# A change to a kernel

A Trainium2 kernel in raw Bass. Each change is traced through the code before it is run; then its result is given, and at the end why.

## The inputs

From the reference program:

~~~python
D_MODEL = 1024
BATCH = 1
SEQ = 128
DEPTH = 2
DEC_BATCH = 1
DEC_SEQ = 128
PAST_LEN = 128
GRID_W = 64
HEAD_DIM = 64
ROPE_THETA = 10000.0
ROPE_FREQS = HEAD_DIM // 4
Q_BLOCK = 128
RMS_EPS = 1e-6
N_EVEN = (DEPTH + 1) // 2
N_ODD = DEPTH // 2
A_Q_HEADS = 8
A_KV_HEADS = 2
A_GROUP = A_Q_HEADS // A_KV_HEADS
B_HEADS = 4
B_V_DIM = 2 * HEAD_DIM
A_Q_W = A_Q_HEADS * HEAD_DIM
A_KV_W = A_KV_HEADS * HEAD_DIM
B_QK_W = B_HEADS * 2 * HEAD_DIM
B_V_W = B_HEADS * B_V_DIM
AB_IN = A_Q_W + 2 * A_KV_W + 2 * B_QK_W + B_V_W
AB_OUT = A_Q_W + B_V_W
AB_SPLITS = (A_Q_W, A_Q_W + A_KV_W, A_Q_W + 2 * A_KV_W, A_Q_W + 2 * A_KV_W + B_QK_W,
             A_Q_W + 2 * A_KV_W + 2 * B_QK_W)
C_HEADS = 16
C_WIDTH = C_HEADS * HEAD_DIM
NA_ROWS = 8
NA_COLS = 16
N_EXPERTS = 16
N_GROUPS = 4
EXPERTS_PER_GROUP = N_EXPERTS // N_GROUPS
TOP_K = 2
D_EXPERT = 1024
kernel_name = 'hybrid_diffusion_prefix_step'
F32 = jnp.float32
~~~

The reference program's inputs, by name, type and shape:

~~~text
x_prompt: float32 [1, 128, 1024]
x_sample: float32 [1, 128, 1024]
cache_a_k: float32 [1, 1, 128, 2, 64]
cache_a_v: float32 [1, 1, 128, 2, 64]
cache_b_k: float32 [1, 1, 128, 4, 2, 64]
cache_b_v: float32 [1, 1, 128, 4, 128]
cache_c_k: float32 [1, 1, 128, 16, 64]
cache_c_v: float32 [1, 1, 128, 16, 64]
c: float32 [1, 1024]
c_ctx: float32 [1024]
w_mod: float32 [2, 1024, 6144]
b_mod: float32 [2, 6144]
norm_mix: float32 [2, 1024]
norm_ffn: float32 [2, 1024]
w_in_ab: float32 [1, 1024, 2304]
w_out_ab: float32 [1, 1024, 1024]
a_q_norm: float32 [1, 64]
a_k_norm: float32 [1, 64]
b_q_norm: float32 [1, 64]
b_k_norm: float32 [1, 64]
lam_q1: float32 [1, 64]
lam_k1: float32 [1, 64]
lam_q2: float32 [1, 64]
lam_k2: float32 [1, 64]
b_subln: float32 [1, 128]
w_in_c: float32 [1, 1024, 3072]
w_out_c: float32 [1, 1024, 1024]
c_q_norm: float32 [1, 64]
c_k_norm: float32 [1, 64]
c_rpb: float32 [1, 16, 15, 31]
w_router: float32 [1024, 16]
b_router: float32 [16]
w_gate: float32 [2, 16, 1024, 1024]
w_up: float32 [2, 16, 1024, 1024]
w_down: float32 [2, 16, 1024, 1024]
~~~

## The kernel

This version passes the check below. Parts that the changes do not touch are left out, as marked.

~~~python
import numpy as np
import concourse.bass as bass
from concourse import mybir
from contextlib import ExitStack
F32 = mybir.dt.float32
I32 = mybir.dt.int32
ALU = mybir.AluOpType
ACT = mybir.ActivationFunctionType
AX = mybir.AxisListType
D = 1024
P = 128
DC = D // P
TT = 2
LAYERS = 2
HD = 64
GRID_W = 64
EPS = 1e-6
SCALE = HD ** -0.5
# ... lines 19 to 21 left out
NE, NG, EG = 16, 4, 4
# ... lines 23 to 25 left out
UC = 512
SLOTS = 6
CAP = 64
ROUNDS_MAX = TT * P // CAP
PAIRS = NE // 2
MOE_UNITS = 12
GC = 4 * UC
# ... lines 33 to 39 stand in the diff
    CONST[_name] = (_at, _n)
    _at += _n
NCONST = _at
NFIRST = CONST["upper"][0]
def constants():
    c = np.zeros((P, NCONST), np.float32)
    def block(name):
        at, n = CONST[name]
        return c[:, at:at + n]
    row, lane = np.arange(P)[:, None], np.arange(P)[None, :]
    block("ident")[:] = row == lane
    block("upper")[:] = row < lane
    block("ones")[:] = 1.0
# ... lines 53 to 59 stand in the diff
    block("rev8")[:] = (row == back[None, :]) / SCALE
    col = np.arange(P) % GRID_W
    first = np.clip(col - NA_COLS // 2, 0, GRID_W - NA_COLS)
    inside = (col[None, :] >= first[:, None]) & (col[None, :] < first[:, None] + NA_COLS)
    block("negrev")[:] = np.where(inside, 0.0, MASKED * SCALE)[back, :]
    block("low4")[:] = (np.arange(4)[None, :] < np.arange(4)[:, None]).reshape(1, 16)
    freq = 10000.0 ** (-np.arange(16, dtype=np.float32) / np.float32(16))
    for half, pos in enumerate((np.arange(P) // GRID_W, np.arange(P) % GRID_W)):
        angle = pos.astype(np.float32)[:, None] * freq.astype(np.float32)[None, :]
        for part, sign in ((0, -1.0), (1, 1.0)):
            at = half * 32 + part * 16
            block("cos")[:, at:at + 16] = np.cos(angle)
            block("ssin")[:, at:at + 16] = sign * np.sin(angle)
    block("before")[:] = -1.0 - CAP * np.repeat(np.arange(ROUNDS_MAX), NE)[None, :]
    block("thr")[:] = CAP * np.arange(1, ROUNDS_MAX)[None, :]
# ... lines 75 to 84 left out
BATCHES = 4
TURNS = 2 * BATCHES
ORDER = {0: (2, 3, 0, 1), 1: (0, 1, 2, 3)}
def turn(l, j):
    return (1 if j < BATCHES else 0), ORDER[l][j % BATCHES]
FILL = {
# ... lines 91 to 113 stand in the diff
        return []
    if kind == "in":
        return [("qkv", l) + rest]
    if kind == "T":
        return [("T", l, rest[0], i) for i in range(2 + K_JOBS[l, rest[0]])]
    if kind == "hT":
        return [("hT", l) + rest + (h,) for h in range(2)]
    if kind == "rt":
        return [("rt", l, rest[0])] + [("hk", l, rest[0], h) for h in range(2)]
    return [(kind, l) + rest]
def dense_units(l):
    return ([("mod", 0, 0, k) for k in range(4) if l == 0] + [("in", l, u) for u in range(IN_UNITS[l])]
            + [("mod", l, g, k) for g in (1, 2) for k in range(4)] + [("out", l, u) for u in range(2)]
            + [("mod", 1, 0, k) for k in range(4) if l == 0])
EMPTIED_BY = {"vecT": "dve", "bT": "dve", "modT": "dve", "T": "act", "S": "act", "PT": "act",
              "O": "dve", "oT": "act", "gb": "act", "wo": "dve", "hk": "act", "rt": "act", "pos": "dve"}
# ... lines 130 to 133 left out
def psum_jobs():
    names = [("vecT",), ("bT",)]
    for l in range(LAYERS):
        def add(*items):
            for item in items:
                names.extend(banks_of(l, item))
        add(("modT", 0), ("hT", 0, 1), ("in", 0, 1), ("hT", 0, 0), ("in", 1, 1), ("in", 2, 1), ("in", 3, 1))
        add(*FILL[l]["head"])
        add(("T", 1))
        add(*FILL[l]["keys"])
        for j in range(2):
            add(*[("S",) + turn(l, j) + (e,) for e in range(2)])
        add(*FILL[l]["scores"])
        for j in range(TURNS):
            t, b = turn(l, j)
# ... lines 149 to 158 stand in the diff
        if kind == "hT":
            return ("act", "dve")[name[4]]
        if kind == "qkv":
            l, u, t = name[1:]
# ... lines 163 to 165 left out
def build(nc, a):
    ctx = ExitStack()
    with ctx:
        def sb(name, shape, dt=F32):
            return ctx.enter_context(nc.sbuf_tensor(name, shape, dt))
        def sem(name):
            return ctx.enter_context(nc.semaphore(name))
# ... lines 173 to 176 left out
        x = sb("x", [P, TT, D])
        hT = sb("hT", [P, DC, TT * P])
        work = sb("work", [P, 15360])
        const = sb("const", [P, NCONST])
        gates = sb("gates", [P, LAYERS, UC])
        gbuf = sb("gbuf", [P, 4, UC])
        tmp = sb("tmp", [P, 2, UC])
        m4 = sb("m4", [P, UC])
# ... lines 185 to 207 left out
        chosen = sb("chosen", [P, TT, NE])
# ... lines 209 to 219 left out
        def K(name):
            at, n = CONST[name]
            return const[:, at:at + n]
# ... lines 223 to 235 left out
        def oT(l, t, c, n=1):
# ... lines 237 to 251 left out
        filled = sem("bank_filled")
# ... lines 253 to 257 left out
        ld_first, ld_const, ld_vec, ld_gb, ld_small, ld_router = (
            sem(n) for n in ("ld_first_const", "ld_const", "ld_vec", "ld_gate_bias", "ld_small", "ld_router"))
        ld_x = [sem(f"ld_x{t}") for t in range(TT)]
# ... lines 261 to 268 left out
        mod_used, mod_emptied, mod_ready, gates_taken = (
            sem(n) for n in ("mod_used", "mod_emptied", "mod_ready", "gates_taken"))
# ... lines 271 to 274 left out
        logit_max, mask_ready, rounds_ready = (sem(n) for n in ("logit_max", "mask_ready", "rounds_ready"))
# ... lines 276 to 288 left out
        number = {name: k for k, (name, _) in enumerate(jobs)}
# ... lines 290 to 320 left out
        def bank_of(name):
            return bank[1 + number[name] % 7]
# ... lines 323 to 336 left out
        block = ctx.enter_context(nc.Block())
        @block.sync
        def _(sp):
# ... lines 340 to 347 left out
            def experts(l):
# ... lines 349 to 372 left out
                sp.wait_ge(filled, fill(("S", l) + turn(l, TURNS - 1) + (1,)))
                load_ahead(0)
                sp.wait_ge(filled, fill(("wo", l, 1, 1)))
# ... lines 376 to 396 left out
            for g in range(N0):
# ... lines 398 to 403 left out
                if g == SLOTS - 1:
                    sp.dma_start(const[:, NFIRST:], a["tables"][:, NFIRST:]).then_inc(ld_const, 16)
# ... lines 406 to 418 left out
        def _(pool):
            pool.memset(cond[:, :, :], 0.0).then_inc(cleared, 1)
            pool.memset(gates[:, :, :], 0.0).then_inc(cleared, 1)
            def power(*which):
                v = powers[which]
                pool.wait_ge(power_asked, list(powers).index(which) + 1)
                pool.tensor_tensor(v, v, K("mhalf")[:, 0:v.shape[1]], ALU.pow).then_inc(power_taken, 1)
# ... lines 426 to 448 left out
            for l in range(LAYERS):
                if l == 1:
                    power("norm", 1, 0, 1)
                    power("norm", 1, 0, 0)
                    pool.wait_ge(filled, fill(("qkv", 1, 1, 1)))
# ... lines 454 to 478 left out
        def _(pe):
            order = iter(range(len(jobs)))
            def bank_free(name):
                k = number[name]
                assert k == next(order), name
                if k >= 7 and k not in after_loop:
                    pe.wait_ge(*emptied_by(jobs[k - 7][0]))
                return bank_of(name)
# ... lines 487 to 491 left out
            def transposes(name, parts):
                b = bank_free(name)
                for i, src in enumerate(parts):
                    ins = pe.transpose(b[:, i * P:(i + 1) * P], src, K("ident"))
                ins.then_inc(filled, 1)
            def mod(l, group, k):
                w = rows2[arrived(("mod", l, group, k))]
                if k == 0 and 3 * l + group:
                    pe.wait_ge(mod_emptied, 3 * l + group)
                for r in range(2):
                    for j in range(4):
                        rows, cols = slice(32 * j, 32 * j + 32), w[:, r, :]
                        if 2 * group + j // 2 in (2, 5):
                            out, cols = sums_bank[rows, :], cols[:, UC * j:UC * (j + 1)]
                        else:
                            out = sums_bank[rows, :].rearrange("m (p c) -> m p c", c=4)
                            cols = cols[:, D * (j // 2):D * (j // 2 + 1)].rearrange("p (q c) -> p q c", c=8)[:, :, 4 * (j % 2):4 * (j % 2) + 4]
                        ins = pe.matmul(out, cond[:, 2 * k + r, :], cols, start=(k, r) == (0, 0), stop=(k, r) == (3, 1),
                                        tile_position=(0, 32 * j))
                ins.then_inc(mod_used, 1)
            def mod_transposed(l, group):
# ... lines 513 to 519 stand in the diff
                for h in range(2):
                    transposes(("hT", l, kind, t, h), [channels(xn(kind, t), 4 * h + i) for i in range(4)])
            def project(l, u, t):
                w = ring[arrived(("in", l, u))]
                n = unit_cols(("in", l, u))
                b = bank_free(("qkv", l, u, t))
                for h in range(2):
                    pe.wait_ge(*emptied_by(("hT", l, 0, t, h)))
                for c in range(DC):
                    ins = pe.matmul(b[:, 0:n], hT[:, c, t * P:(t + 1) * P], w[:, c, 0:n], start=c == 0, stop=c == DC - 1)
                ins.then_inc(filled, 1)
            def gate_rows(l, kind, u, t):
                i, b = 4 * kind + 2 * u + t, bank_free(("gb", l, kind, u, t))
                pe.wait_ge(ld_const, 16)
                pe.wait_ge(ld_gb, 128)
                pe.wait_ge(gates_taken, 2 * l + kind + 1)
                pe.matmul(b[:, :], K("selg")[:, i:i + 1].to_broadcast([P, P]), gates[:, l, :], start=True, stop=True).then_inc(filled, 1)
            def out_project(l, u, t):
                w = ring[arrived(("out", l, u))]
                b = bank_free(("wo", l, u, t))
                pe.wait_ge(*emptied_by(("O", l, t, ORDER[l][-1])))
                if l == 0:
                    pe.wait_ge(*emptied_by(("oT", 0, t)))
                for c in range(DC):
                    ins = pe.matmul(b[:, :], oT(l, t, c), w[:, c, :], start=c == 0, stop=c == DC - 1)
                ins.then_inc(filled, 1)
            def outputs_transposed(l, t):
                pe.wait_ge(o_ready, 2 - t)
                transposes(("oT", l, t), [qkv[t][:, 768 + i * P:768 + (i + 1) * P] for i in range(4)])
            def heads_transposed(l, t):
# ... lines 550 to 565 left out
            def scores(l, j):
                t, b = turn(l, j)
                if j % BATCHES == 0:
                    for i in range(2 + K_JOBS[l, t]):
                        pe.wait_ge(*emptied_by(("T", l, t, i)))
                nk = P * (1 + t)
                biased = (l, t) == (1, 1)
                if biased and j == 0:
                    pe.wait_ge(ld_const, 16)
                    pe.wait_ge(bias_masked, 1)
                banks = [bank_free(("S", l, t, b, e)) for e in range(2)]
                for i in range(2):
                    for e in range(2):
# ... lines 579 to 583 left out
                        if i == 1 and not biased:
                            ins.then_inc(filled, 1)
                    for e in range(2) if biased else ():
                        ins = pe.matmul(banks[e][:, i * nk + P:(i + 1) * nk], K("rev8"), bias[:, 4 * b + 2 * i + e, :],
                                        start=False, stop=True)
                        if i == 1:
                            ins.then_inc(filled, 1)
            def probs_transposed(l, j):
                t, b = turn(l, j)
                pe.wait_ge(shared, l * TURNS + j + 1)
# ... lines 594 to 598 left out
            def values(l, j):
# ... lines 600 to 614 left out
                elif l == 0:
                    for kc in range(1 + t):
                        for e in range(2):
                            ins = pe.matmul(ob[64 * e:64 * e + 64, 0:2 * P], keys(kc, 640 + HD * b, 128 + HD * b, HD),
                                            pt[:, 4 * kc + 2 * e:4 * kc + 2 * e + 2, :], start=kc == 0, stop=kc == t,
                                            tile_position=(0, 64 * e))
                else:
                    for i in range(2):
                        for kc in range(1 + t):
                            for e in range(2):
                                at = HD * (4 * b + 2 * i + e)
                                ins = pe.matmul(ob[64 * e:64 * e + 64, i * P:(i + 1) * P], keys(kc, 2 * C_W + at, C_W + at, HD),
                                                pt[:, 4 * kc + 2 * e + i, :], start=kc == 0, stop=kc == t,
                                                tile_position=(0, 64 * e))
                ins.then_inc(filled, 1)
            def logits(l, t):
                for h in range(2):
                    pe.wait_ge(*emptied_by(("hT", l, 1, t, h)))
                pe.wait_ge(ld_router, 32)
                b = bank_free(("rt", l, t))
                for c in range(DC):
                    ins = pe.matmul(b[:, 0:NE], hT[:, c, t * P:(t + 1) * P], wr[:, c, :], start=c == 0, stop=c == DC - 1)
# ... lines 637 to 647 stand in the diff
                meanwhile(l, "keys")
                scores(l, 0)
                scores(l, 1)
                meanwhile(l, "scores")
                for j in range(TURNS):
# ... lines 653 to 669 stand in the diff
                    pe.wait_ge(m["picked"], n + 1)
                    for h in range(2):
                        if not first:
                            pe.wait_ge(m["gate_taken"], 2 * n + h - 1)
                        for c in range(4):
                            for t in range(TT):
# ... lines 676 to 756 left out
            for name, rows in ((("vecT",), vecs), (("bT",), bvec)):
                n, b = rows.shape[0], bank_free(name)
                for c in range(DC):
                    ins = pe.transpose(b[:, c * n:(c + 1) * n], channels(rows, c), K("ident")[0:n, 0:n])
                ins.then_inc(filled, 1)
            pe.wait_ge(cond_ready, 1)
            for k in range(4):
                mod(0, 0, k)
            for l in range(LAYERS):
                if l == 1:
                    pe.wait_ge(M[0]["y_added"], r_end * (4 * PAIRS) + 4)
                mod_transposed(l, 0)
                norm(l, 0, 1)
                project(l, 0, 1)
                norm(l, 0, 0)
# ... lines 772 to 794 stand in the diff
            def mod(l, group):
                g = 3 * l + group
                act.wait_ge(mod_used, 4 * g + 4)
                if g:
                    act.wait_ge(filled, fill(("modT",) + divmod(g - 1, 3)))
                    act.wait_ge(gates_taken, 2 * l + max(group - 1, 0))
                act.activation(m4[:, :], sums_bank[:, :], ACT.Copy).then_inc(mod_emptied, 1)
            def norm(l, kind, t):
                done = 4 * (2 * l + kind)
                act.wait_ge(*((ld_x[t], 16) if done == 0 else (x_ready, done - t * (1 + kind))))
                act.activation(xn(kind, t), x[:, t, :], ACT.Square, accum_out=ss[:, t:t + 1]).then_inc(ssq_ready, 1)
            def modulate(l, kind, t):
                act.wait_ge(mod_ready, 2 * l + kind + 1)
                name = ("hT", l, kind, t, 0)
                act.wait_ge(filled, fill(name))
                for c in range(4):
                    ins = act.activation(hT[:, c, t * P:(t + 1) * P], bank_of(name)[:, c * P:(c + 1) * P], ACT.Identity,
                                         bias=modc[:, l, 2 * kind, t, c:c + 1], scale=modc[:, l, 2 * kind + 1, t, c:c + 1])
                ins.then_inc(emptied["act"], 1)
            def router(l, t):
                name = ("rt", l, t)
                act.wait_ge(logit_max, TT * l + 2 - t)
                act.activation(sco[:, t, :], bank_of(name)[:, 0:NE], ACT.Exp, bias=st2[:, t:t + 1],
                               accum_out=st2[:, 2 + t:3 + t]).then_inc(emptied["act"], 1)
                act.wait_ge(out_kv[l], 64 if l == 0 else 32)
                for h in range(2):
                    name = ("hk", l, t, h)
                    act.wait_ge(filled, fill(name))
                    act.activation(htok(t)[:, h * UC:(h + 1) * UC], bank_of(name)[:, :], ACT.Copy).then_inc(emptied["act"], 1)
            def project(l, u, t):
                name, n, m = ("qkv", l, u, t), unit_cols(("in", l, u)), squared_cols(l, u)
                b = bank_of(name)
                act.wait_ge(filled, fill(name))
# ... lines 828 to 834 left out
            def heads_transposed(l, t):
                own = P * t
                for i in range(2 + K_JOBS[l, t]):
                    name = ("T", l, t, i)
                    act.wait_ge(filled, fill(name))
# ... lines 840 to 856 left out
            def exps(l, j):
                t, b = turn(l, j)
                nk = P * (1 + t)
                act.wait_ge(max_ready, l * TURNS + j + 1)
                if j >= 2:
                    pt, pb = turn(l, j - 2)
                    act.wait_ge(filled, fill(("PT", l, pt, pb, pt_jobs(l, pt, pb) - 1)))
# ... lines 864 to 869 left out
            def probs_transposed(l, j):
# ... lines 871 to 873 left out
                for k in range(pt_jobs(l, t, b)):
                    name = ("PT", l, t, b, k)
                    act.wait_ge(filled, fill(name))
# ... lines 877 to 879 left out
            def outputs_transposed(l, t):
                act.wait_ge(filled, fill(("oT", 0, t)))
                act.activation(oT(0, t, 4, 4), bank_of(("oT", 0, t))[:, :], ACT.Copy).then_inc(emptied["act"], 1)
            def spread_gate(l, kind, u, t):
                name = ("gb", l, kind, u, t)
                act.wait_ge(filled, fill(name))
# ... lines 886 to 889 left out
                act.activation(gbuf[:, 2 * t + u, :], bank_of(name)[:, :], ACT.Copy).then_inc(emptied["act"], 1)
            def meanwhile(l, point):
                for item in FILL[l].get(point, []):
                    if item[0] == "in" and engine_of[("qkv", l) + item[1:]] == "act" or item[0] == "in" and squared_cols(l, item[1]):
                        project(l, *item[1:])
                    elif item[0] == "modT":
                        mod(l, item[1])
                    elif item[0] in ("gb", "oT", "hT", "T"):
                        {"gb": spread_gate, "oT": outputs_transposed, "hT": modulate, "T": heads_transposed}[item[0]](l, *item[1:])
            def attention(l):
                meanwhile(l, "head")
                heads_transposed(l, 1)
                meanwhile(l, "keys")
                exps(l, 0)
                exps(l, 1)
                meanwhile(l, "scores")
                for j in range(TURNS):
                    probs_transposed(l, j)
                    if j == 6:
# ... lines 909 to 915 stand in the diff
                    for h in range(2):
                        act.wait_ge(m["gathered"], 2 * n + h + 1)
                        act.activation(hgT[:, 4 * h:4 * h + 4, :], bank[h][:, :].rearrange("p (c s) -> p c s", c=4),
                                       ACT.Copy).then_inc(m["hg_ready"], 1)
# ... lines 920 to 948 left out
            for l in range(LAYERS):
                norm(l, 0, 1)
                norm(l, 0, 0)
                if l == 0:
                    mod(0, 0)
                modulate(l, 0, 1)
                project(l, 0, 1)
                modulate(l, 0, 0)
                for u in range(1, 4):
                    project(l, u, 1)
                if l == 0:
# ... lines 960 to 967 stand in the diff
                router(l, 0)
                if l == 0:
                    mod(1, 0)
                spread_gate(l, 1, 0, 0)
                spread_gate(l, 1, 1, 0)
                experts(l)
        @block.vector
        def _(dve):
# ... lines 976 to 980 left out
            def ask(which, n):
                v = powers[which]
                dve.tensor_scalar(v, v, 1.0 / n, EPS, ALU.mult, ALU.add).then_inc(power_asked, 1)
            def taken(which):
                dve.wait_ge(power_taken, list(powers).index(which) + 1)
# ... lines 986 to 992 stand in the diff
                    ins = dve.tensor_tensor(modc[:, l, v4, :, :].rearrange("p t (j c) -> p t j c", j=2), columns[:, :, j:j + 2, :],
                                            bT[:, 48 * l + 8 * v:48 * l + 8 * v + 8].rearrange("p (j c) -> p j c", j=2).unsqueeze(1).to_broadcast([P, TT, 2, 4]),
                                            ALU.add)
                ins.then_inc(emptied["dve"], 1)
                for v in (2, 5):
                    if v // 2 == group:
                        for u in range(2):
                            j = 2 * (v % 2) + u
                            ins = dve.tensor_copy(gates[32 * j:32 * j + 2, l, :], m4[32 * j:32 * j + 2, :])
                        ins.then_inc(gates_taken, 1)
                if group != 1:
                    dve.wait_ge(*emptied_by(name))
                    dst, g0 = modc[:, l, 1 if group == 0 else 3, :, :], 16 + 8 * group + 8 * l
                    dve.scalar_tensor_tensor(out=dst, in0=dst, scalar=1.0, in1=vT[:, g0:g0 + 8].unsqueeze(1).to_broadcast([P, TT, DC]),
                                             op0=ALU.add, op1=ALU.mult).then_inc(mod_ready, 1)
            def norm_asked(l, kind, t):
                dve.wait_ge(ssq_ready, 2 * (2 * l + kind) + 2 - t)
                ask(("norm", l, kind, t), D)
            def normed_rows(l, kind, t):
                taken(("norm", l, kind, t))
                dve.tensor_scalar(xn(kind, t), x[:, t, :], ss[:, t:t + 1], None, ALU.mult).then_inc(xn_ready, 1)
            def modulate(l, kind, t):
                dve.wait_ge(mod_ready, 2 * l + kind + 1)
                name = ("hT", l, kind, t, 1)
                dve.wait_ge(filled, fill(name))
                for c in range(4):
                    ins = dve.tensor_scalar(hT[:, 4 + c, t * P:(t + 1) * P], bank_of(name)[:, c * P:(c + 1) * P],
                                            modc[:, l, 2 * kind + 1, t, 4 + c:5 + c], modc[:, l, 2 * kind, t, 4 + c:5 + c],
                                            ALU.mult, ALU.add)
                ins.then_inc(emptied["dve"], 1)
            def largest_logit(l, t):
                name = ("rt", l, t)
                dve.wait_ge(filled, fill(name))
                then(dve.tensor_reduce(st2[:, t:t + 1], bank_of(name)[:, 0:NE], AX.X, ALU.max))
                dve.tensor_scalar(st2[:, t:t + 1], st2[:, t:t + 1], -1.0, None, ALU.mult).then_inc(logit_max, 1)
            def project(l, u, t):
                name, n, m = ("qkv", l, u, t), unit_cols(("in", l, u)), squared_cols(l, u)
                if m:
                    dve.wait_ge(squares, squares_of(name))
                    at = 32 * t + u * (UC // HD)
                    dve.tensor_reduce(hss[:, at:at + m // HD], bank_of(name)[:, 0:m].rearrange("p (h d) -> p h d", d=HD),
                                      AX.X, ALU.add).then_inc(emptied["dve"], 1)
                elif t == 1:
                    dve.wait_ge(filled, fill(name))
                    dve.tensor_copy(qkv[1][:, u * UC:u * UC + n], bank_of(name)[:, 0:n]).then_inc(emptied["dve"], 1)
# ... lines 1038 to 1056 left out
            def rotate():
                dve.wait_ge(ld_const, 16)
# ... lines 1059 to 1073 left out
            def mask_bias():
                dve.wait_ge(ld_const, 16)
                dve.wait_ge(ld_bias, 64)
                dve.tensor_tensor(bias, bias, K("negrev").unsqueeze(1).to_broadcast([P, 16, P]), ALU.add).then_inc(bias_masked, 1)
            def maxima(l, j):
# ... lines 1079 to 1082 left out
                for e in range(2):
                    name = ("S", l, t, b, e)
                    dve.wait_ge(filled, fill(name))
# ... lines 1086 to 1106 left out
            def outputs(l, j):
                t, b = turn(l, j)
                name = ("O", l, t, b)
                dve.wait_ge(filled, fill(name))
                at = 768 + 256 * (b - 2)
                dst = qkv[t][:, at:at + 256] if l == 0 and b >= 2 else oT(l, t, 2 * b, 2)
                dve.tensor_copy(dst, bank_of(name)[:, 0:256]).then_inc(emptied["dve"], 1)
            def sub_asked(t):
                v = qkv[t][:, 768:1280].rearrange("p (h d) -> p h d", h=4)
                w = qkv[t][:, 0:512].rearrange("p (h d) -> p h d", h=4)
                dve.wait_ge(*emptied_by(("O", 0, t, 3)))
                then(dve.tensor_tensor(w, v, v, ALU.mult))
                then(dve.tensor_reduce(powers["sub", 0, t], w, AX.X, ALU.add))
                ask(("sub", 0, t), 2 * HD)
            def sub_norm(t):
                v = qkv[t][:, 768:1280].rearrange("p (h d) -> p h d", h=4)
                taken(("sub", 0, t))
                then(dve.tensor_tensor(v, v, powers["sub", 0, t].unsqueeze(2).to_broadcast([P, 4, 2 * HD]), ALU.mult))
                dve.tensor_tensor(v, v, subg[:, :].unsqueeze(1).to_broadcast([P, 4, 2 * HD]), ALU.mult).then_inc(o_ready, 1)
            def out_project(l, u, t):
                name, k, cols = ("wo", l, u, t), 2 * t + u, slice(u * UC, (u + 1) * UC)
                dve.wait_ge(*emptied_by(("gb", l, 0, u, t)))
                dve.wait_ge(filled, fill(name))
                dve.tensor_tensor(tmp[:, k % 2, :], bank_of(name)[:, :], gbuf[:, k, :], ALU.mult).then_inc(emptied["dve"], 1)
                dve.wait_ge(*emptied_by(name))
                dve.tensor_tensor(x[:, t, cols], x[:, t, cols], tmp[:, k % 2, :], ALU.add).then_inc(x_ready, 1)
            def meanwhile(l, point):
                for item in FILL[l].get(point, []):
                    if item[0] in ("in", "modT", "wo", "hT"):
                        {"in": project, "modT": mod, "wo": out_project, "hT": modulate}[item[0]](l, *item[1:])
            def attention(l):
                meanwhile(l, "head")
                if l == 1:
                    mask_bias()
                meanwhile(l, "keys")
# ... lines 1142 to 1144 left out
                meanwhile(l, "scores")
                qk_asked(l, 0)
                for j in range(TURNS):
                    if j + 1 < TURNS:
                        shares(l, j + 1)
                    if j == 6:
                        norm_asked(l, 1, 1)
                    if j + 2 < TURNS:
                        maxima(l, j + 2)
# ... lines 1154 to 1166 stand in the diff
                others = v.unsqueeze(2).to_broadcast([P, groups, width, width])
                n = groups * width * width
                more = cmp[:, 0:n].rearrange("p (g i j) -> p g i j", i=width, j=width)
                same = cmq[:, 0:n].rearrange("p (g i j) -> p g i j", i=width, j=width)
                dve.tensor_tensor(more, others, mine, ALU.is_gt)
                then(dve.tensor_tensor(same, others, mine, ALU.is_equal))
                low = K("low4").rearrange("p (i j) -> p i j", i=4).unsqueeze(1).to_broadcast([P, groups, width, width])
                then(dve.tensor_tensor(same, same, low, ALU.mult))
                then(dve.tensor_tensor(more, more, same, ALU.add))
                then(dve.tensor_reduce(out.rearrange("p (g i) -> p g i", i=width), more, AX.X, ALU.add))
            def router(l):
                flat = lambda v: v[:, :, :].rearrange("p t e -> p (t e)")
                per_token = lambda v: v.unsqueeze(2).to_broadcast([P, TT, NE])
                for t in range(TT):
                    dve.wait_ge(*emptied_by(("rt", l, t)))
                then(dve.reciprocal(st2[:, 2:4], st2[:, 2:4]))
                then(dve.tensor_tensor(sco[:, :, :], sco[:, :, :], per_token(st2[:, 2:4]), ALU.mult))
                then(dve.tensor_tensor(sel[:, :, :], sco[:, :, :], br[:, :].unsqueeze(1).to_broadcast([P, TT, NE]), ALU.add))
                dve.wait_ge(ld_const, 16)
                beaten(flat(top), flat(sel), TT * NG, EG)
                then(dve.tensor_scalar(flat(top), flat(top), float(EG - 2), None, ALU.is_lt))
                then(dve.tensor_tensor(flat(chosen), flat(sel), flat(top), ALU.mult))
                then(dve.tensor_reduce(gsum[:, :], flat(chosen).rearrange("p (g i) -> p g i", i=EG), AX.X, ALU.add))
                beaten(cnt8[:, :], gsum[:, :], TT, NG)
                then(dve.tensor_scalar(cnt8[:, :], cnt8[:, :], 0.0, None, ALU.is_equal))
                dve.tensor_tensor(flat(chosen).rearrange("p (g i) -> p g i", i=EG), flat(top).rearrange("p (g i) -> p g i", i=EG),
                                  cnt8[:, :].unsqueeze(2).to_broadcast([P, TT * NG, EG]), ALU.mult).then_inc(mask_ready, 1)
                dve.wait_ge(mask_ready, l + 1)
                then(dve.tensor_tensor(gate[:, :, :], sco[:, :, :], chosen[:, :, :], ALU.mult))
                then(dve.tensor_reduce(st2[:, 2:4], gate[:, :, :], AX.X, ALU.add))
                then(dve.reciprocal(st2[:, 2:4], st2[:, 2:4]))
                then(dve.tensor_tensor(gate[:, :, :], gate[:, :, :], per_token(st2[:, 2:4]), ALU.mult))
                by_rounds = lambda v: v.unsqueeze(1).to_broadcast([P, ROUNDS_MAX, NE])
                table = lambda v, t: v[:, t, 0:ROUNDS_MAX * NE].rearrange("p (r e) -> p r e", e=NE)
                dve.memset(slot_t[:, :, ROUNDS_MAX * NE:], -1.0)
                dve.memset(gate_t[:, :, ROUNDS_MAX * NE:], 0.0)
                for t in range(TT):
                    dve.tensor_copy(table(gate_t, t), by_rounds(gate[:, t, :]))
                name = ("pos", l)
                dve.wait_ge(filled, fill(name))
                b = bank_of(name)
                dve.scalar_tensor_tensor(out=slot_of[:, :, :], in0=b[:, 0:32].rearrange("p (t e) -> p t e", t=TT), scalar=1.0,
                                         in1=chosen[:, :, :], op0=ALU.add, op1=ALU.mult)
                dve.tensor_reduce(cnt[:, 0:1], b[:, 32:48], AX.X, ALU.max).then_inc(emptied["dve"], 1)
                dve.wait_ge(*emptied_by(name))
                for t in range(TT):
                    ins = dve.tensor_tensor(table(slot_t, t), by_rounds(slot_of[:, t, :]), K("before").rearrange("p (r e) -> p r e", e=NE), ALU.add)
                then(ins)
            def count_rounds(l):
                then(dve.tensor_scalar(cmp[:, 0:ROUNDS_MAX - 1], K("thr"), cnt[:, 0:1], None, ALU.is_lt))
                then(dve.tensor_reduce(cnt[:, 1:2], cmp[:, 0:ROUNDS_MAX - 1], AX.X, ALU.add))
                dve.tensor_scalar(rounds[:, :], cnt[:, 1:2], 1.0, None, ALU.add).then_inc(rounds_ready, 1)
                dve.wait_ge(rounds_ready, l + 1)
            def experts(l):
# ... lines 1221 to 1243 left out
                def add_scattered(n):
                    for h in range(2):
                        for t in (1, 0):
                            dve.wait_ge(m["scattered"], 4 * n + (2 * h + 2 - t))
                            cols = slice(h * UC, (h + 1) * UC)
                            dve.tensor_tensor(y[:, t, cols], y[:, t, cols], bank[4 + 2 * t + h][:, :], ALU.add).then_inc(m["y_added"], 1)
# ... lines 1250 to 1271 left out
                for u in range(2):
                    for t in range(TT):
                        cols = slice(u * UC, (u + 1) * UC)
                        dve.wait_ge(*emptied_by(("gb", l, 1, u, t)))
# ... lines 1276 to 1278 left out
                for u in range(2):
                    for t in (1, 0):
# ... lines 1281 to 1284 left out
                        dve.tensor_tensor(x[:, t, cols], x[:, t, cols], tmp[:, t, :], ALU.add).then_inc(x_ready, 1)
            for name, dst in ((("vecT",), vT), (("bT",), bT)):
                dve.wait_ge(filled, fill(name))
                dve.tensor_copy(dst[:, :].rearrange("p (r c) -> p c r", c=DC),
                                bank_of(name)[:, 0:dst.shape[1]].rearrange("p (c r) -> p c r", c=DC)).then_inc(emptied["dve"], 1)
# ... lines 1290 to 1293 left out
            for l in range(LAYERS):
# ... lines 1295 to 1297 left out
                mod(l, 0)
                modulate(l, 0, 1)
                project(l, 0, 1)
                modulate(l, 0, 0)
                if l == 0:
                    dve.wait_ge(ld_small, 16 * 11)
                    then(dve.tensor_tensor(lamw[:, :, :], lamv[:, 0:4:2, :], lamv[:, 1:4:2, :], ALU.mult))
                    dve.tensor_reduce(lam[:, 0:2], lamw[:, :, :], AX.X, ALU.add).then_inc(lam_dot, 1)
                    then(dve.tensor_scalar(subg[:, :], subg[:, :], 1.0 - LAM_INIT, None, ALU.mult))
                for u in range(1, 4):
                    project(l, u, 1)
                qk_asked(l, 1)
                qk_norm(l, 1)
                if l == 0:
                    rotate()
                    dve.wait_ge(lam_exp, 1)
# ... lines 1314 to 1322 stand in the diff
                largest_logit(l, 0)
                router(l)
                experts(l)
_INS = ["x_prompt", "x_sample", "cache_a_k", "cache_a_v", "cache_b_k", "cache_b_v", "cache_c_k", "cache_c_v",
# ... lines 1327 to 1333 left out
def kernel(**inputs):
# ... lines 1335 to 1338 left out
    for name in _INS:
        arr = np.ascontiguousarray(inputs[name])
# ... lines 1341 to 1344 left out
    for name, shape in _OUTS:
        flat = nc.dram_tensor("out_" + name, (P, int(np.prod(shape)) // P), F32, kind="ExternalOutput").ap()
# ... lines 1347 to 1350 left out
~~~

## The check

Each version is built for the chip and then run in the instruction-level simulator with its race detector on. The run must end, and the outputs must be finite and agree with the reference within bounds. A version can fail by a data race, a semaphore race, a deadlock, NaN or inf, wrong values, a read of memory that it has not written, or a refusal by the build. The simulator fills memory that was never written with NaN and refuses most reads of bytes that still belong to an earlier tile.

## Change 1, to the kernel above

~~~diff
--- before.py
+++ after.py
@@ -33,7 +33,7 @@
 AHEAD = 2
 CONST = {}
 _at = 0
-for _name, _n in (("ident", P), ("selj", 8), ("mhalf", HD),
+for _name, _n in (("ident", P), ("mhalf", HD),
                   ("upper", P), ("ones", P), ("iota", CAP), ("selg", 8), ("rev8", P),
                   ("negrev", P), ("low4", 16), ("cos", HD), ("ssin", HD), ("thr", ROUNDS_MAX - 1),
                   ("before", ROUNDS_MAX * NE)):
@@ -53,7 +53,6 @@
     block("iota")[:] = np.arange(CAP)[None, :]
     for j in range(4):
         for t in range(TT):
-            block("selj")[:, 2 * j + t] = np.arange(P) == 32 * j + t
             block("selg")[:, 2 * j + t] = (np.arange(P) == 32 * j + t) | (np.arange(P) == 32 * j + 2)
     block("mhalf")[:] = -0.5
     back = np.arange(P) - np.arange(P) % GRID_W + GRID_W - 1 - np.arange(P) % GRID_W
@@ -91,23 +90,31 @@
     0: {"head": [("in", 4, 1), ("in", 0, 0), ("in", 1, 0)],
         "keys": [("in", 2, 0)],
         "scores": [("in", 3, 0)],
-        0: [("in", 4, 0), ("mod", 1, 0)],
-        1: [("T", 0), ("mod", 1, 1), ("mod", 1, 2)],
-        2: [("mod", 1, 3), ("modT", 1), ("mod", 2, 0)],
-        3: [("gb", 0, 0, 1), ("gb", 0, 1, 1), ("mod", 2, 1), ("mod", 2, 2), ("oT", 1)],
-        4: [("mod", 2, 3), ("modT", 2), ("wo", 0, 1)],
+        0: [("in", 4, 0), ("mod", 0, 1, 0)],
+        1: [("T", 0), ("mod", 0, 1, 1), ("mod", 0, 1, 2), ("mod", 0, 1, 3)],
+        2: [("modT", 1), ("mod", 0, 2, 0), ("mod", 0, 2, 1)],
+        3: [("gb", 0, 0, 1), ("gb", 0, 1, 1), ("mod", 0, 2, 2), ("oT", 1), ("mod", 0, 2, 3)],
+        4: [("wo", 0, 1), ("modT", 2)],
         5: [("wo", 1, 1)],
-        6: [("gb", 0, 0, 0), ("gb", 0, 1, 0), ("oT", 0), ("hT", 1, 1)]},
+        (6,): [("gb", 0, 0, 0), ("gb", 0, 1, 0)],
+        6: [("oT", 0)],
+        (7,): [("mod", 1, 0, 0)],
+        7: [("hT", 1, 1), ("wo", 0, 0), ("rt", 1), ("wo", 1, 0), ("gb", 1, 0, 1), ("gb", 1, 1, 1), ("mod", 1, 0, 1),
+            ("hT", 1, 0), ("mod", 1, 0, 2), ("rt", 0), ("mod", 1, 0, 3), ("pos",), ("gb", 1, 0, 0), ("gb", 1, 1, 0)]},
     1: {"head": [("in", 4, 1), ("in", 5, 1)],
         "keys": [("in", 0, 0), ("in", 1, 0)],
         "scores": [("in", 2, 0), ("in", 3, 0)],
         0: [("in", 4, 0)],
         1: [("T", 0), ("in", 5, 0)],
-        2: [("mod", 1, 0), ("mod", 1, 1)],
-        3: [("mod", 1, 2), ("mod", 1, 3), ("modT", 1), ("gb", 0, 0, 1), ("gb", 0, 1, 1), ("mod", 2, 0)],
-        4: [("mod", 2, 1), ("mod", 2, 2), ("mod", 2, 3), ("modT", 2), ("wo", 0, 1)],
-        5: [("wo", 1, 1)],
-        6: [("gb", 0, 0, 0), ("gb", 0, 1, 0), ("hT", 1, 1)]}}
+        2: [("mod", 1, 1, 0), ("mod", 1, 1, 1)],
+        3: [("mod", 1, 1, 2), ("mod", 1, 1, 3)],
+        4: [("modT", 1), ("mod", 1, 2, 0), ("mod", 1, 2, 1), ("gb", 0, 0, 1), ("gb", 0, 1, 1), ("wo", 0, 1)],
+        5: [("mod", 1, 2, 2), ("mod", 1, 2, 3), ("wo", 1, 1)],
+        (6,): [("gb", 0, 0, 0)],
+        6: [("modT", 2)],
+        (7,): [("gb", 0, 1, 0)],
+        7: [("hT", 1, 1), ("wo", 0, 0), ("wo", 1, 0), ("rt", 1), ("gb", 1, 0, 1), ("gb", 1, 1, 1),
+            ("hT", 1, 0), ("rt", 0), ("pos",), ("gb", 1, 0, 0), ("gb", 1, 1, 0)]}}
 def banks_of(l, item):
     kind, rest = item[0], item[1:]
     if kind == "mod":
@@ -149,10 +156,9 @@
             add(*[("PT", t, b, k) for k in range(pt_jobs(l, t, b))])
             if j + 2 < TURNS:
                 add(*[("S",) + turn(l, j + 2) + (e,) for e in range(2)])
+            add(*FILL[l].get((j,), []))
             add(("O", t, b))
-            add(*FILL[l].get(j, []))
-        add(("rt", 1), ("wo", 0, 0), ("wo", 1, 0), ("gb", 1, 0, 1), ("gb", 1, 1, 1), ("hT", 1, 0),
-            ("rt", 0), ("pos",), ("gb", 1, 0, 0), ("gb", 1, 1, 0))
+            add(*FILL[l][j])
         names.append(None)
     def engine(name):
         kind = name[0]
@@ -513,7 +519,7 @@
                 pe.wait_ge(mod_emptied, 3 * l + group + 1)
                 b = bank_free(("modT", l, group))
                 for c in range(4):
-                    ins = pe.matmul(b[:, 8 * c:8 * c + 8], m4.rearrange("r (p c) -> r c p", c=4)[:, c, :], K("selj"), start=True, stop=True)
+                    ins = pe.transpose(b[:, c * P:(c + 1) * P], m4.rearrange("r (p c) -> r c p", c=4)[:, c, :], K("ident"))
                 ins.then_inc(filled, 1)
             def norm(l, kind, t):
                 pe.wait_ge(xn_ready, 4 * l + 2 * kind + 2 - t)
@@ -637,11 +643,23 @@
                 ins.then_inc(filled, 1)
                 for h in range(2):
                     transposes(("hk", l, t, h), [hT[:, 4 * h + i, t * P:(t + 1) * P] for i in range(4)])
+            def positions(l):
+                pe.wait_ge(ld_const, 16)
+                pe.wait_ge(mask_ready, l + 1)
+                b = bank_free(("pos", l))
+                pe.matmul(b[:, 0:16], K("upper"), chosen[:, 0, :], start=True, stop=True)
+                pe.matmul(b[:, 16:32], K("upper"), chosen[:, 1, :], start=True, stop=False)
+                pe.matmul(b[:, 16:32], K("ones"), chosen[:, 0, :], start=False, stop=True)
+                pe.matmul(b[:, 32:48], K("ones"), chosen[:, 0, :], start=True, stop=False)
+                pe.matmul(b[:, 32:48], K("ones"), chosen[:, 1, :], start=False, stop=True).then_inc(filled, 1)
             def meanwhile(l, point):
-                job = {"in": project, "mod": mod, "modT": mod_transposed, "gb": gate_rows, "wo": out_project,
-                       "oT": outputs_transposed, "hT": norm, "T": heads_transposed}
+                job = {"in": project, "modT": mod_transposed, "gb": gate_rows, "wo": out_project, "rt": logits,
+                       "oT": outputs_transposed, "hT": norm, "T": heads_transposed, "pos": positions}
                 for item in FILL[l].get(point, []):
-                    job[item[0]](l, *item[1:])
+                    if item[0] == "mod":
+                        mod(*item[1:])
+                    else:
+                        job[item[0]](l, *item[1:])
             def attention(l):
                 meanwhile(l, "head")
                 heads_transposed(l, 1)
@@ -653,17 +671,9 @@
                     probs_transposed(l, j)
                     if j + 2 < TURNS:
                         scores(l, j + 2)
+                    meanwhile(l, (j,))
                     values(l, j)
                     meanwhile(l, j)
-            def positions(l):
-                pe.wait_ge(ld_const, 16)
-                pe.wait_ge(mask_ready, l + 1)
-                b = bank_free(("pos", l))
-                pe.matmul(b[:, 0:16], K("upper"), chosen[:, 0, :], start=True, stop=True)
-                pe.matmul(b[:, 16:32], K("upper"), chosen[:, 1, :], start=True, stop=False)
-                pe.matmul(b[:, 16:32], K("ones"), chosen[:, 0, :], start=False, stop=True)
-                pe.matmul(b[:, 32:48], K("ones"), chosen[:, 0, :], start=True, stop=False)
-                pe.matmul(b[:, 32:48], K("ones"), chosen[:, 1, :], start=False, stop=True).then_inc(filled, 1)
             def experts(l):
                 m = M[l]
                 def gather(n, first=False):
@@ -772,23 +782,6 @@
                 for u in range(1, 4):
                     project(l, u, 1)
                 attention(l)
-                logits(l, 1)
-                out_project(l, 0, 0)
-                out_project(l, 1, 0)
-                gate_rows(l, 1, 0, 1)
-                gate_rows(l, 1, 1, 1)
-                if l == 0:
-                    mod(1, 0, 0)
-                norm(l, 1, 0)
-                if l == 0:
-                    mod(1, 0, 1)
-                logits(l, 0)
-                if l == 0:
-                    mod(1, 0, 2)
-                    mod(1, 0, 3)
-                positions(l)
-                gate_rows(l, 1, 0, 0)
-                gate_rows(l, 1, 1, 0)
                 r_end = experts(l)
         @block.scalar
         def _(act):
@@ -909,7 +902,9 @@
                         norm(l, 1, 1)
                     if j + 2 < TURNS:
                         exps(l, j + 2)
-                    meanwhile(l, j)
+                    meanwhile(l, (j,))
+                    if j + 1 < TURNS:
+                        meanwhile(l, j)
             def experts(l):
                 m = M[l]
                 def gathered(n):
@@ -960,8 +955,12 @@
                     act.wait_ge(lam_dot, 1)
                     act.activation(lam[:, 2:4], lam[:, 0:2], ACT.Exp).then_inc(lam_exp, 1)
                 attention(l)
-                router(l, 1)
+                modulate(l, 1, 1)
+                if l == 0:
+                    router(0, 1)
                 norm(l, 1, 0)
+                if l == 1:
+                    router(1, 1)
                 spread_gate(l, 1, 0, 1)
                 spread_gate(l, 1, 1, 1)
                 modulate(l, 1, 0)
@@ -986,7 +985,7 @@
             def mod(l, group):
                 name = ("modT", l, group)
                 dve.wait_ge(filled, fill(name))
-                columns = bank_of(name)[:, 0:32].rearrange("p (c j t) -> p t j c", c=4, j=4)
+                columns = bank_of(name)[:, :].rearrange("p (c j s) -> p s j c", c=4, j=4)[:, 0:TT, :, :]
                 shaped = [v for v in (2 * group, 2 * group + 1) if v not in (2, 5)]
                 for v in shaped:
                     v4, j = v - v // 3, 2 * (v % 2)
@@ -1154,13 +1153,13 @@
                     outputs(l, j)
                     if j == 0:
                         qk_norm(l, 0)
-                    if l == 0 and j in (2, 6):
-                        sub_norm(1 if j == 2 else 0)
+                    if l == 0 and j in (1, 5):
+                        sub_asked(1 if j == 1 else 0)
+                        sub_norm(1 if j == 1 else 0)
                     if j == 6:
                         normed_rows(l, 1, 1)
-                    meanwhile(l, j)
-                    if l == 0 and j in (1, 5):
-                        sub_asked(1 if j == 1 else 0)
+                    if j + 1 < TURNS:
+                        meanwhile(l, j)
             def beaten(out, values, groups, width):
                 v = values.rearrange("p (g i) -> p g i", i=width)
                 mine = v.unsqueeze(3).to_broadcast([P, groups, width, width])
@@ -1314,9 +1313,13 @@
                     then(dve.tensor_tensor(lam[:, 0:1], lam[:, 3:4], lam[:, 2:3], ALU.subtract))
                     then(dve.tensor_scalar(lam[:, 0:1], lam[:, 0:1], -LAM_INIT, None, ALU.add))
                 attention(l)
-                largest_logit(l, 1)
+                modulate(l, 1, 1)
                 out_project(l, 0, 0)
+                if l == 0:
+                    largest_logit(0, 1)
                 out_project(l, 1, 0)
+                if l == 1:
+                    largest_logit(1, 1)
                 norm_asked(l, 1, 0)
                 normed_rows(l, 1, 0)
                 modulate(l, 1, 0)
~~~

### Trace

1. The diff, in order.
 - `CONST` loses `selj`, so `NFIRST` is 128 + 64 = 192; `constants()` drops its fill.
 - `FILL` is rescheduled. It gains tuple keys `(6,)`, `(7,)` and a key 7, and `mod` items carry their layer. `psum_jobs` places `(j,)` items before `O`, and the old tail moves into key 7.
 - `mod_transposed` uses four 128-column transposes instead of `selj` matmuls.
 - PE: `positions` moves, `meanwhile` handles `rt`, `pos` and `mod`, and the tail is removed.
 - ACT: `meanwhile(l, (j,))` is added, key 7 is skipped, and the tail calls `modulate`, `router` and `norm` explicitly.
 - DVE: new `columns` view, `sub_asked`/`sub_norm` together at j 1 and 5, new tail.

2. Is the transposed layout the same data? Block c writes `b[p, 128c + s'] = m4[s', 4p+c]`. Viewing the 512 columns as (c=4, j=4, s=32) and taking s 0..1 gives row 32j+t, which is what `selj` selected. The output is 4 × 128 fp32 = 2 KiB, one bank. The view is [P, 2, 4, 4], and `j:j+2` gives the [P, 2, 2, 4] that the add expects. `ident` lies at columns 0..127, inside the first load. The four 32-row column tiles fill `sums_bank`, and `cond` is cleared by the pool, so every m4 row has data. Correct.

3. Does PE issue jobs in `psum_jobs` order? PE does PT j, S j+2, `(j,)`, O j, key j, and so does the list. Layer 0 end: PT6, gb, gb, O6, oT0, PT7, O7, hT×2, wo00, rt1, hk×2, wo10, gb×2, hT×2, rt0, hk×2, pos, gb×2. All keys 0..7 exist in both layers, so `FILL[l][j]` resolves.

4. Does each emptying engine keep that order? ACT in layer 0: PT6, gb, gb, oT0, PT7, hT, rt1 with its hk, gb, gb, hT, rt0 with its hk, gb, gb. DVE: O4, wo01, modT2, O5, wo11, O6, O7, hT, wo00, wo10, hT, pos. In layer 1 DVE has O4, modT1, wo01, O5, wo11, O6, modT2, O7, hT, wo00, wo10. ACT has gb00 then `mod(1,2)` at j=6, and gb10 after PT7. All agree with the list.

5. Can `sub_norm` right after `sub_asked` hang? At j=1, `outputs` empties `O(0,1,3)`, then the power is asked and taken. The DVE request order remains qk 0, sub 1, sub 0, norm(1,1). The pool's lines are partly left out; the printed order gives no cycle. `o_ready` becomes 1 at j=1 and 2 at j=5, ahead of oT1 (j=3) and oT0 (j=6).

6. Do the modulation handshakes close? Layer 0: `mod(0,1,*)` is issued at j 0 and 1, so `mod_used` is 8 before ACT's `mod(0,1)` at j=2. `mod(0,2,3)` at j=3 makes 12 before j=4. Layer 1: 20 after j=3, ACT copies at j=4 with `gates_taken` 2; 24 after j=5, ACT copies at j=6 needing `gates_taken` 3, which DVE's `mod(1,1)` gave at j=4. m4 is overwritten only after `filled` for the previous modT and that gate count. No deadlock here.

7. Who touches `gates` around the moved gate jobs? DVE in `mod(l, 2)` handles v=5, with j = 2 and 3: `dve.tensor_copy(gates[32 * j:32 * j + 2, l, :], m4[...])` writes partitions 64..65 and 96..97, then raises `gates_taken` to 2l+2. PE in `gate_rows` reads `gates[:, l, :]`, all 128 partitions, even for kind 0. Its wait is `pe.wait_ge(gates_taken, 2 * l + kind + 1)`, which for l=1, kind 0 is 3. So that wait alone does not order a kind-0 gate job against the group-2 write.

8. Did the earlier schedule order them otherwise? There modT2 stood at j=4. The j=3 gate jobs preceded its fill, so DVE wrote after their read. The j=6 gate jobs came after PT6, whose `shared` count of 15 is raised by `shares(1, 6)` in DVE's j=5, after the j=4 `mod`. Both sides were ordered.

9. New layer 0: modT2 is still at j=4 and the gate jobs are at j=3 and `(6,)`. PT6 waits for `shared` 7, raised in DVE's j=5. Ordered.

10. New layer 1, early gate jobs: gb(0,0,1) and gb(0,1,1) at j=4 and gb(0,0,0) at `(6,)` are issued before modT2 at key 6, and DVE's write follows modT2's `filled`. MATMULs complete in program order by the Trainium skill's TensorE page, so that covers these reads.

11. New layer 1, gb(0,1,0) at `(7,)`: PE's order is modT2, PT7, gb(0,1,0). DVE's j=6 order is `shares(1, 7)`, `norm_asked`, `maxima` skipped, `outputs(6)`, `normed_rows`, then `meanwhile(1, 6)` with `mod(1, 2)`.
 - PT7 waits for `shared` 1·8+7+1 = 16, raised by `shares(1, 7)`, ahead of the gate write.
 - Counting back seven from gb(0,1,0): PT7, modT2, O6, gb00, PT6, wo11, O5. Its bank wait is for O5 emptied, in DVE's j=5. If PT7 took an extra bank the count would reach only wo11, still before `mod(1,2)`.
 - PT7's own bank wait falls on S7b, an ACT exp.
 - `ld_const` and `ld_gb` are old loads, and `gates_taken` 3 came at j=4.
 None waits for `gates_taken` 4 or for modT2 emptied.

12. Does the reverse order hold, DVE after PE's read? `mod(1,2)` waits only for modT2's `filled`, which precedes gb(0,1,0), plus its own DVE counts. So the write to gates[64:66, 1, :] and [96:98, 1, :] and the matmul's moving read of those bytes are unordered either way. The selector is zero on those rows, so the values would probably survive, but the accesses overlap in bytes. The window is also narrow: a few small DVE operations against one transpose job.

13. Other moved accesses: `norm(1,1,0)` ahead of `router(1,1)` still waits for `x_ready` 12; `hT` for (1,1) is written later than before; `positions` keeps its `mask_ready` wait. The gbuf waits in `spread_gate` are partly left out and are not counted.

14. Weighing: layout, job order and handshakes trace clean. The unordered pair on `gates` in layer 1 exists on every schedule in the happens-before sense, and nothing found earlier stops the run. The forecast is a data race reported between PE's gb(0,1,0) read and DVE's group-2 gate copy.

Verdict before the run: it fails with a data race (chance of passing: 12 in 100).

### Result

The version failed with a data race.

~~~text
RaceCondition: Single-core race (core 0)
WRITE(gates) without proper synchronization with prior op READ(gates) which is PE instruction #1888, but this WRITE is only synchronized with PE instructions through #1883.
Prior Instruction I-2356 :  PE Matmult wait:S[gates_taken]>=3 out=[dt.float32@bank3_set:[[512, 128], [1, 512]]] in=[dt.float32@gates_set+512:[[1024, 128], [1, 512]], dt.float32@const_set+514:[[987, 128], [0, 128]]] start_tensor_calc=True stop_tensor_calc=True tile_size=(128, 128) tile_position=(0, 0)  update:S[bank_filled]++1
Current Instruction I-4191 : DVE TensorCopy out=[dt.float32@gates_set+66048:[[1024, 2], [1, 512]]] in=[dt.float32@m4_set+32768:[[512, 2], [1, 512]]] 
~~~

## Trying a fix

Steps 11 and 12 found this. The READ, #1888, uses `const_set+514`, selector 2: gb(0,1,0), matmul on `gates_set+512`. The WRITE at `gates_set+66048` starts at partition 64, layer 1. DVE is synchronized only through #1883. The gate job must precede modT2, as layer 0's `(6,)` arranges.

~~~diff
--- before.py
+++ after.py
@@ -111,7 +111,6 @@
         4: [("modT", 1), ("mod", 1, 2, 0), ("mod", 1, 2, 1), ("gb", 0, 0, 1), ("gb", 0, 1, 1), ("wo", 0, 1)],
         5: [("mod", 1, 2, 2), ("mod", 1, 2, 3), ("wo", 1, 1)],
-        (6,): [("gb", 0, 0, 0)],
+        (6,): [("gb", 0, 0, 0), ("gb", 0, 1, 0)],
         6: [("modT", 2)],
-        (7,): [("gb", 0, 1, 0)],
         7: [("hT", 1, 1), ("wo", 0, 0), ("wo", 1, 0), ("rt", 1), ("gb", 1, 0, 1), ("gb", 1, 1, 1),
             ("hT", 1, 0), ("rt", 0), ("pos",), ("gb", 1, 0, 0), ("gb", 1, 1, 0)]}}
~~~

Both gate reads now precede modT2 on PE, and DVE's group-2 copy waits for modT2's fill. The shared table moves PE, ACT and bank order together: ACT empties PT6, gb00, gb10, PT7. Bank waits shift by one job; with one PT job, gb10 looks back to PT5 and PT7 to O5, both emptied earlier. The layer 1 tail may still hide a fault, and `spread_gate` is partly left out, but no cycle appears. Chance of passing: 88 in 100.

The patched version passed the check.

The pass confirms the added order in the simulator; no chip ran it. It cures the fault and gives up the `(7,)` placement between PT7 and O7. "must precede modT2" is too strong: a wait for `gates_taken` 4 in the `(7,)` job would also order them. "as layer 0's `(6,)` arranges" is false: its `("modT", 2)` is at key 4, before both jobs. `gate_rows` still waits `2 * l + kind + 1`, so kind 0 is protected only by the places in the table together with waits of other jobs: DVE's wait for modT2's fill where the gate job stands before modT2, and PT6's `shared` wait for the `(6,)` jobs of layer 0.

## Why change 1 failed

The gate matmul reads all of `gates[:, l, :]`, while its kind-0 wait counts no copy after that of group 1 of its layer. The group-2 copy waits on PE only as far as modT2's fill, and gb(0,1,0) comes after modT2. Before the change modT2 also came first, but at key 4, and PT6's `shared` wait ordered the copy before the read. The change moved modT2 to key 6, so that the copy comes after `shares(1, 7)` and PT7's wait no longer covers it. The rule comes from the message: a write must be synchronized with a prior read. The Trainium skill's architecture page calls unsynchronized concurrent access a real hazard. Yet `selg` column 2 is zero on rows 64, 65, 96 and 97, and both old and new values are finite, so by the code only the checker objects (not run on a chip).

The trace in hindsight. The forecast was right. Steps 7, 11 and 12 decided it: the wait of 3, the PT7 `shared` count of 16, the bank wait on O5 and DVE's fill-only wait recount correctly. Step 5 rested on left-out Pool lines, and step 13 left the gbuf waits uncounted. The patched version, which keeps the transposes, the `sub_norm` placement and all of the new job order but one gate job, settles those doubts for its own order in the simulator. It does not test the gbuf wait of gb(0,1,0) in the `(7,)` place.

To carry over. When a schedule change moves a write or a read of one buffer, in either direction, check again that some chain of waits orders the two. For a reader and a writer on two engines, either the reader waits, itself or through an earlier job on its engine, for a count that covers the write, or the write waits in the same way for a count that covers the read. For a reader that takes a whole buffer, this check includes the rows that it multiplies by zero.
